# A change to a kernel

A Trainium2 kernel in raw Bass. Each change is traced through the code before it is run; then its result is given, and at the end why.

## The inputs

From the reference program:

~~~python
D_MODEL = 1024
BATCH = 1
SEQ = 256
DEPTH = 2
N_A_LAYERS = DEPTH // 2
N_B_LAYERS = DEPTH - N_A_LAYERS
SSM_EXPAND = 2
D_INNER = SSM_EXPAND * D_MODEL
SSM_HEAD_DIM = 64
SSM_HEADS = D_INNER // SSM_HEAD_DIM
SSM_GROUPS = 4
SSM_STATE = 128
CONV_WIDTH = 4
CHUNK = 256
CONV_DIM = D_INNER + 2 * SSM_GROUPS * SSM_STATE
SSM_IN_DIM = D_INNER + CONV_DIM + SSM_HEADS
MLA_HEADS = 16
QK_NOPE = 64
QK_ROPE = 32
V_HEAD = 64
Q_LORA = 384
KV_LORA = 256
ROPE_BASE = 10000.0
Q_BLOCK = 128
MLA_IN_DIM = Q_LORA + MLA_HEADS * V_HEAD
EPS = 1e-6
MIX_WIDTH = D_MODEL
ATT_WIDTH = MIX_WIDTH // 2
FOURIER_WIDTH = MIX_WIDTH - ATT_WIDTH
N_HEADS = 8
HEAD_DIM = ATT_WIDTH // (2 * N_HEADS)
V_HEAD_DIM = 2 * HEAD_DIM
N_FGROUPS = 4
FGROUP_DIM = FOURIER_WIDTH // N_FGROUPS
IN_COLS = 3 * ATT_WIDTH + FOURIER_WIDTH
D_FF = ((8 * D_MODEL + 3 * 256 - 1) // (3 * 256)) * 256
LN_EPS = 1e-5
SUBLN_EPS = 1e-5
ALPHA = (2.0 * DEPTH) ** 0.25
BETA = (8.0 * DEPTH) ** -0.25
LAMBDA_STD = 0.1
def setup_inputs(seed=0):
    out = dict(first_inputs(seed))
    for name, value in second_inputs(seed + 1).items():
        if name != "x":
            out[name + "_2"] = value
    return out
def setup_inputs(seed=0):
    import zlib
    import numpy as np
    out = dict(_drawn_inputs(seed))
    spreads = {}
    factors = {'g_pre': 4.7,
     'ssm_conv_b': 4.995,
     'ssm_g_out': 7.182,
     'kv_g_in': 8.0,
     'kv_g_latent': 8.0,
     'mla_g_q': 8.0,
     'g_final': 5.251,
     'ln_in_g_2': 5.166,
     'ln_in_b_2': 3.84,
     'lam_params_2': 2.725,
     'subln_g_2': 40.258,
     'b_f_2': 35.855,
     'ln1_g_2': 3.946,
     'ln1_b_2': 3.719,
     'ln2_g_2': 3.865,
     'ln2_b_2': 10.217}
    for name, (base, spread) in spreads.items():
        noise = np.random.default_rng([zlib.crc32(name.encode()), seed]).standard_normal(out[name].shape)
        drawn = base * np.exp(spread * noise) if base else spread * noise
        out[name] = __import__('jax').numpy.asarray(drawn.astype(out[name].dtype))
    for name, factor in factors.items():
        out[name] = (out[name] * factor).astype(out[name].dtype)
    return out
~~~

## The kernel

This version passes the check below. Parts that the changes do not touch are left out, as marked.

~~~python
import math
from contextlib import ExitStack
import numpy as np
import concourse.bass as bass
from concourse import mybir
F32 = mybir.dt.float32
F32R = mybir.dt.float32r
I32 = mybir.dt.int32
ACT = mybir.ActivationFunctionType
ALU = mybir.AluOpType
AX = mybir.AxisListType.X
P = 128
S = 256
T = S // P
# ... lines 15 to 17 left out
D_INNER, SSM_HEADS, SSM_GROUPS, SSM_STATE, SSM_HD = 2048, 32, 4, 128, 64
CONV_DIM, CONV_W = D_INNER + 2 * SSM_GROUPS * SSM_STATE, 4
HPG = SSM_HEADS // SSM_GROUPS
# ... lines 21 to 33 left out
NEG, BIG = -1e30, 3e38
# ... lines 35 to 49 left out
Q_ROTATED_AT = {0: (1, 0), 1: (1, 1), 4: (2, 0), 5: (2, 1)}
def unit_plan():
    plan = [("bc", i) for i in range(4)] + [("xs", i) for i in range(8)]
    plan += [("z", i) for i in range(8)] + [("ssm_out", i) for i in range(8)]
    plan += [("ckv", 0), ("cq", 0), ("cq", 1), ("gate", 0), ("gate", 1), ("kv_up", 0), ("uq", 0)]
    plan += [("uq", 1), ("kv_up", 1), ("uq", 2), ("gate", 2), ("gate", 3)]
    plan += [("mla_out", i) for i in range(4)]
    for l in range(DEPTH):
        plan += [("vu", l, 0), ("vu", l, 1)] + [("qk", l, i) for i in QK_ORDER]
        plan += [("vu", l, 2), ("vu", l, 3)]
        plan += [("w_o", l, i) for i in (2, 3, 0, 1)]
        for j in range(FF_UNITS + 2):
            if j < FF_UNITS:
                plan += [("gu", l, j, 0), ("gu", l, j, 1)]
# ... lines 64 to 70 stand in the diff
INTER_AT = 1
def score_bank_uses():
    uses = [("pair", 0), ("pair", 1)]
    for p in range(PAIRS):
        if p % 4 == INTER_AT:
            uses += [("inter", p // 4)]
        if p + 2 < PAIRS:
            uses += [("pair", p + 2)]
    return uses
X_USES = score_bank_uses()
X_USE = {use: n for n, use in enumerate(X_USES)}
WHOLE_FROM = ("ssm_out", 1)
GAINED = {("ckv", 0): ("kv_g", 0, 8, KV_LORA)}
for _i in range(2):
# ... lines 85 to 130 left out
for _name, _w in (("ident", P), ("tri", P), ("mask3", 3 * P), ("causal", 3 * P), ("dist", T * S),
# ... lines 132 to 145 left out
def build(nc, x, wstream, tables, vecs, rows, pos, wsmall, wf, params, out):
    with ExitStack() as ctx:
        def sb(name, shape, dt=F32):
            return ctx.enter_context(nc.sbuf_tensor(name, shape, dt))
        def sem(name):
            return ctx.enter_context(nc.semaphore(name))
        raw = sb("raw", [P, RAW, UW])
        whi = sb("whi", [P, SPL, UW], F32R)
        wlo = sb("wlo", [P, SPL, UW], F32R)
        ahi = sb("ahi", [P, KT, S], F32R)
        alo = sb("alo", [P, KT, S], F32R)
        bhi = sb("bhi", [P, KT, S], F32R)
        blo = sb("blo", [P, KT, S], F32R)
        res = sb("res", [P, T, D])
        tab = sb("tab", [P, TAB_W])
        vec = sb("vec", [P, VEC_W])
        row = sb("row", [P, ROW_W])
        wst = sb("wst", [P, KT, P], F32R)
        wst4 = wst[:, :, :].rearrange("p k (a b c) -> p k a b c", a=2, b=2)
        par = sb("par", [P, 2, 2, D])
        ones = sb("ones", [P, P])
        neghalf = sb("neghalf", [P, 16])
        posi = sb("posi", [P, T], I32)
        posf = sb("posf", [P, T])
        trig = sb("trig", [P, 6, T, HR])
        small = sb("small", [P, 960])
        arena = sb("arena", [P, 13312])
        ps = ctx.enter_context(nc.psum_tensor("ps", [P, 8, 512], F32))
        G = [ps[:, i, :] for i in range(4)]
        X = [ps[:, 4 + i, :] for i in range(2)]
# ... lines 176 to 187 left out
        ident = const("ident")
        tri = const("tri")
# ... lines 190 to 200 left out
        clx = small[:, at[0] - 320:at[0] - 192].rearrange("p (t r h) -> p t r h", t=T, r=2)
        ncl, ex, earg = sp[2], sp[3], sp[4][:, 0:32]
# ... lines 203 to 208 left out
        dcf = scal(2 * 2)
        oss = scal(2 * NH)
        ors = scal(2 * NH)
        bst = scal(24)
        mv = scal(4)
        half_scale = scal(T)
        zb = arena[:, 0:4096].rearrange("p (t c) -> p t c", t=T)
        xsb = arena[:, 4096:8192].rearrange("p (t c) -> p t c", t=T)
        cbm = arena[:, 8192:9728].rearrange("p (g c) -> p g c", g=SSM_GROUPS)
        bct = arena[:, 9728:11776].rearrange("p (k c) -> p k c", k=8)
        mring = arena[:, 9728:9728 + MR * S].rearrange("p (r c) -> p r c", r=MR)
        xer = arena[:, 11264:12288].rearrange("p (r c) -> p r c", r=2)
        yin = arena[:, 12288:12800]
        dxr = par[:, 1].rearrange("p r (t c) -> p r t c", t=T)
# ... lines 223 to 230 stand in the diff
        xsf = arena[:, 1024:2048].rearrange("p (r k c) -> p r k c", r=2, k=2)
        conv = arena[:, 3072:4096].rearrange("p (r c) -> p r c", r=4)
        qb = arena[:, 0:3072].rearrange("p (t c) -> p t c", t=T)
        kb = arena[:, 3072:6144].rearrange("p (t c) -> p t c", t=T)
        vb = arena[:, 6144:8192].rearrange("p (t c) -> p t c", t=T)
        gb = arena[:, 8192:10240].rearrange("p (t c) -> p t c", t=T)
        xn1 = arena[:, 6144:8192].rearrange("p (t c) -> p t c", t=T)
        cn = arena[:, 10240:10752].rearrange("p (t c) -> p t c", t=T)
        qn = arena[:, 10752:11520].rearrange("p (t c) -> p t c", t=T)
        qkr = arena[:, 10240:11264].rearrange("p (r c) -> p r c", r=2)
        smr = arena[:, 11264:12032].rearrange("p (r c) -> p r c", r=2)
        ptr = arena[:, 12032:12800].rearrange("p (r c) -> p r c", r=2)
        rtmp = arena[:, 12800:13312]
        qkt = arena[:, 0:2048].rearrange("p (k c) -> p k c", k=8)
# ... lines 245 to 263 left out
        w_loaded = [sem(f"w_loaded{i}") for i in range(RAW)]
        w_hi, w_lo_v, w_lo_p, w_used = sem("w_hi"), sem("w_lo_v"), sem("w_lo_p"), sem("w_used")
        par_in = [sem("par_in0"), sem("par_in1")]
        tp_full = sem("tp_full")
        tp_hi = sem("tp_hi")
        tp_v, tp_a = sem("tp_v"), sem("tp_a")
        dve_step, act_step, pool_step = sem("dve_step"), sem("act_step"), sem("pool_step")
        const_set = sem("const_set")
        sq_done = sem("sq_done")
        rs_done = sem("rs_done")
        xn_done = sem("xn_done")
        neg_a = sem("neg_a")
        dt_psum, dt_exp, dt_pre, dt_done = sem("dt_psum"), sem("dt_exp"), sem("dt_pre"), sem("dt_done")
        cum_psum, cum_done, cumt_psum = sem("cum_psum"), sem("cum_done"), sem("cumt_psum")
        conv_step = sem("conv_step")
        tap_done, conv_done, conv_act = (sem("tap_done"), sem("conv_done"),
                                                  sem("conv_act"))
        cb_psum, cb_done = sem("cb_psum"), sem("cb_done")
        clh_hi, clh_done, ex_done, bc_psum, e_done, m_done = (
            sem("clh_hi"), sem("clh_done"), sem("ex_done"), sem("bc_psum"), sem("e_done"), sem("m_done"))
        xdt_done, xe_done, int_psum, int_read = (
            sem("xdt_done"), sem("xe_done"), sem("int_psum"), sem("int_read"))
        y_head, dx_done, y_raw, z_copied, z_silu = (
            sem("y_head"), sem("dx_done"), sem("y_raw"), sem("z_copied"), sem("z_silu"))
        y_gated, y_norm = sem("y_gated"), sem("y_norm")
        acc_psum, acc_read, lead_t0 = sem("acc_psum"), sem("acc_read"), sem("lead_t0")
        ckv_psum, gate_done = (sem("ckv_psum"), sem("gate_done"))
        gate_tanh, half_done = sem("gate_tanh"), sem("half_done")
        kv_read, uq_read, part_psum = sem("kv_read"), sem("uq_read"), sem("part_psum")
        ckv_read, cn_done, qn_done = sem("ckv_read"), sem("cn_done"), sem("qn_done")
        trig_pre, trig_sin, trig_done = sem("trig_pre"), sem("trig_sin"), sem("trig_done")
        q_rope, k_rope = sem("q_rope"), sem("k_rope")
        s_psum, s_max, p_done = sem("s_psum"), sem("s_max"), sem("p_done")
        o_psum, o_gated = sem("o_psum"), sem("o_gated")
        r_final = sem("r_final")
        qk_done, v_done, u_done = (sem("qk_done"), sem("v_done"), sem("u_done"))
        ds_psum, ds_max, dp_done, da_done = sem("ds_psum"), sem("ds_max"), sem("dp_done"), sem("da_done")
# ... lines 301 to 314 left out
            def until(self, name, ahead=AHEAD):
                while self.n < min(UNIT[name] + 1 + ahead, NU):
                    self.one(self.n)
                    self.n += 1
# ... lines 319 to 351 left out
        def _(pe):
# ... lines 353 to 364 left out
            def tile_products(name, t, ah, al, kts, nks, width, banks, first, last):
# ... lines 366 to 370 left out
                for i, k in enumerate(kts):
# ... lines 372 to 376 left out
                    for b in range(nb):
                        c = slice(b * cw, (b + 1) * cw)
                        pe.matmul(banks[b][:, 0:cw], h_, wh[:, i, c], start=st, stop=False,
                                  skip_group_check=True)
                        pe.matmul(banks[b][:, 0:cw], h_, wl[:, i, c], start=False, stop=False,
                                  skip_group_check=True)
                    for b in range(nb):
                        c = slice(b * cw, (b + 1) * cw)
                        mm = pe.matmul(banks[b][:, 0:cw], l_, wh[:, i, c], start=False,
                                       stop=last and i == nks - 1, skip_group_check=True)
# ... lines 387 to 391 left out
            def turned(name, ah, al, bank, when=None):
# ... lines 393 to 395 left out
                for c in range(2):
                    o = bank[:, c * S:(c + 1) * S]
                    cc = slice(c * P, (c + 1) * P)
                    for k in range(KT):
# ... lines 400 to 403 left out
                        pe.matmul(o, wh[:, k, cc], ah[:, k, :], start=(k == 0), stop=False,
                                  skip_group_check=True)
                        pe.matmul(o, wh[:, k, cc], al[:, k, :], start=False, stop=False,
                                  skip_group_check=True)
                        mm = pe.matmul(o, wl[:, k, cc], ah[:, k, :], start=False, stop=(k == KT - 1),
                                       skip_group_check=True)
# ... lines 410 to 415 left out
            def turn_pair(name, src, c0, n=2):
                bank = fill(name)
                for k in range(n):
                    for t in range(T):
                        tr = pe.transpose(bank[:, k * S + t * P:k * S + (t + 1) * P],
                                          src[:, t, c0 + k * P:c0 + (k + 1) * P], ident)
                tr.then_inc(tp_full, 1)
            def narrow(out, ah, al, c):
                for k in range(KT):
                    pe.matmul(out, wst[:, k, c:c + 64], ah[:, k, :], start=(k == 0), stop=False,
                              skip_group_check=True)
                    mm = pe.matmul(out[0:32], wst[:, k, c:c + 32], al[:, k, :], start=False,
                                   stop=(k == KT - 1), skip_group_check=True)
                return mm
            def keep_busy(bank, n):
                for _ in range(n):
                    pe.matmul(bank, ones[:, :], ones[:, :].unsqueeze(1).to_broadcast([P, 4, P]),
                              start=True, stop=True)
            def narrow_turn(bank, c0):
                for t in range(T):
                    tr = pe.matmul(bank[:, c0 + t * 32:c0 + (t + 1) * 32], cumt[:, t * P:(t + 1) * P],
                                   const("ident2")[0:64, :], start=True, stop=True, skip_group_check=True)
# ... lines 438 to 441 left out
            for t in range(T):
                pe.wait_ge(xn_done, t + 1)
                for j in range(4):
                    bank = bank_of(FILL["x", j])
                    for k in range(2):
                        tr = pe.transpose(bank[:, k * S + t * P:k * S + (t + 1) * P],
                                          xn[:, t, (2 * j + k) * P:(2 * j + k + 1) * P], ident)
# ... lines 449 to 451 left out
            def xs_turn(i):
                pe.wait_ge(conv_act, 2 * (4 + i) + 2)
                bank = fill(("xs", i))
                for t in range(T):
                    for k in range(2):
                        tr = pe.transpose(bank[:, t * S + k * P:t * S + (k + 1) * P],
                                          xsf[:, i % 2, k, t * P:(t + 1) * P], ident)
                tr.then_inc(tp_full, 1)
            def group_products(g):
                if g < 2:
                    pe.wait_ge((cum_done, clh_done)[g], 1)
                else:
                    pe.wait_ge(cb_done, g - 1)
                pe.matmul(X[g % 2][:, 0:S], bct[:, g, 0:P], bct[:, 4 + g, :], start=True, stop=True,
                          skip_group_check=True)
                pe.matmul(X[g % 2][:, S:S + P], bct[:, g, P:S], bct[:, 4 + g, P:S], start=True,
                          stop=True, skip_group_check=True).then_inc(cb_psum, 1)
# ... lines 469 to 471 left out
            for i in range(12):
# ... lines 473 to 483 left out
                if i == CUM_AT:
                    pe.wait_ge(tab_in, 16)
                    pe.wait_ge(dt_done, 1)
                    pe.matmul(X[0][:, 0:64], tri, dta, start=True, stop=True,
                              skip_group_check=True)
                    pe.matmul(X[0][:, 64:96], ones[:], dta[:, 0:32], start=True, stop=True,
                              skip_group_check=True).then_inc(cum_psum, 1)
                if i == CUM_AT + 1:
                    pe.wait_ge(cum_done, 1)
                    for t in range(T):
                        tr = pe.transpose(X[1][0:64, t * P:(t + 1) * P], clx[:, t, :, :], ident)
# ... lines 495 to 504 left out
            def z_piece(q, k):
# ... lines 506 to 518 left out
                l_ = alo[:, 4 * i + k, t * P:(t + 1) * P]
                pe.matmul(bank, h_, wh[:, k, :], start=(i == 0 and k == 0), stop=False,
                          skip_group_check=True)
                pe.matmul(bank, h_, wl[:, k, :], start=False, stop=False, skip_group_check=True)
                mm = pe.matmul(bank, l_, wh[:, k, :], start=False, stop=(i == 1 and k == 3),
                               skip_group_check=True)
                if t == 1 and k == 3:
                    mm.then_inc(w_used, 1)
            def z_half(q):
                for k in range(4):
                    z_piece(q, k)
            def score_bank(use):
                n = X_USE[use]
                if n < 2:
                    pe.wait_ge(cb_done, 3 + n)
# ... lines 534 to 540 stand in the diff
            def cum_rows(p):
# ... lines 542 to 553 stand in the diff
                pe.wait_ge(xe_done, g + 1)
                pe.matmul(bank, cbm[:, g, P:S], xer[:, g % 2, :], start=True, stop=True
                          ).then_inc(int_psum, 1)
            YB = [[G[2], G[3]], [TP[0], TP[1]]]
            def scan_head(h):
                g = h // HPG
                if h % HPG == 0:
                    pe.wait_ge(xdt_done, T * (g + 1))
                    if g == 0:
                        pe.wait_ge(conv_done, 24)
                    if g >= 2:
                        pe.wait_ge(y_raw, T * (g - 1))
                pe.wait_ge(m_done, h + 1)
                m = mring[:, h % MR, :]
                o = slice(h % HPG * SSM_HD, (h % HPG + 1) * SSM_HD)
                xc = slice(h * SSM_HD, (h + 1) * SSM_HD)
                b0, b1 = YB[g % 2]
                pe.matmul(b0[:, o], m[:, 0:P], xsb[:, 0, xc], start=True, stop=True,
                          skip_group_check=True)
                pe.matmul(b1[:, o], m[:, P:S], xsb[:, 1, xc], start=True, stop=True,
                          skip_group_check=True).then_inc(y_head, 1)
            def y_turn(g):
                pe.wait_ge(y_raw, T * SSM_GROUPS)
                pe.wait_ge(y_norm, T * g + T)
                for j in range(2):
                    turn_pair(("y", g, j), zb, g * GW + 2 * j * P)
            cum_rows(0)
            cum_rows(1)
            z_half(0)
            xs_turn(6)
            z_half(1)
            z_half(2)
            xs_turn(7)
            z_half(3)
            pe.wait_ge(tp_a, emptied(FILL["xs", 7])[1])
            for p in range(PAIRS):
                if p % 4 == INTER_AT:
                    inter(p // 4)
                if p + 2 < PAIRS:
                    cum_rows(p + 2)
                z_piece(4 + p // 2, 2 * (p % 2))
                scan_head(2 * p)
                scan_head(2 * p + 1)
                z_piece(4 + p // 2, 2 * (p % 2) + 1)
            z_half(12)
            z_half(13)
# ... lines 600 to 606 stand in the diff
                s_ = first_half_ready(name)
                c = slice(b * 512, (b + 1) * 512)
                for i, k in enumerate(kts):
                    rest_ready(name, (i + 1) * D)
                    wh = whi[:, s_, i * D:(i + 1) * D][:, c]
                    wl = wlo[:, s_, i * D:(i + 1) * D][:, c]
                    h_ = ah[:, k, t * P:(t + 1) * P]
                    l_ = al[:, k, t * P:(t + 1) * P]
                    pe.matmul(bank, h_, wh, start=first and i == 0, stop=False, skip_group_check=True)
                    pe.matmul(bank, h_, wl, start=False, stop=False, skip_group_check=True)
                    mm = pe.matmul(bank, l_, wh, start=False, stop=last and i == len(kts) - 1,
                                   skip_group_check=True)
                return mm
            def acc_tail(stage, names, n0, ah_of, between):
# ... lines 621 to 644 left out
            def turn_tile(name, t, half_ready):
                for b in range(2):
                    half_ready(b)
                    bank = fill((*name, t, b))
                    for k in range(4):
                        c = (4 * b + k) * P
                        tr = pe.transpose(bank[:, k * P:(k + 1) * P], res[:, t, c:c + P], ident)
# ... lines 652 to 706 left out
            def part(n):
# ... lines 708 to 742 left out
                pe.matmul(G[2 + t], ah[:, ka, tt], whi[:, s_, cc], start=first, stop=False,
                          skip_group_check=True)
                pe.matmul(G[2 + t], ah[:, ka, tt], wlo[:, s_, cc], start=False, stop=False,
                          skip_group_check=True)
                mm = pe.matmul(G[2 + t], al[:, ka, tt], whi[:, s_, cc], start=False, stop=stop,
                               skip_group_check=True)
# ... lines 749 to 752 left out
            def mla_turn(h):
# ... lines 754 to 759 left out
                for t in range(T):
                    pe.transpose(bank[0:QKD, t * P:(t + 1) * P], qb[:, t, hc], ident)
                for t in range(T):
                    tr = pe.transpose(bank[0:QKD, S + t * P:S + (t + 1) * P], kb[:, t, hc], ident)
                tr.then_inc(tp_full, 1)
            def mla_scores(h):
# ... lines 766 to 771 left out
                pe.matmul(X[h % 2][:, 0:S], r[:, P:S], r[:, S:2 * S], start=True, stop=True,
                          skip_group_check=True)
                pe.matmul(X[h % 2][:, S:S + P], r[:, 0:P], r[:, S:S + P], start=True, stop=True,
                          skip_group_check=True).then_inc(s_psum, 1)
            def mla_pt(h):
                pe.wait_ge(p_done, h + 1)
                bank = fill(("pt", h))
                for b in range(3):
                    tr = pe.transpose(bank[:, b * P:(b + 1) * P], smr[:, h % 2, b * P:(b + 1) * P],
                                      ident)
                tr.then_inc(tp_full, 1)
            def mla_pv(h):
# ... lines 784 to 794 left out
                pe.matmul(G[b][:, o], r[:, 2 * P:3 * P], vb[:, 0, vc], start=True, stop=True,
                          skip_group_check=True)
                pe.matmul(G[b + 1][:, o], r[:, 0:P], vb[:, 0, vc], start=True, stop=False,
                          skip_group_check=True)
                mm = pe.matmul(G[b + 1][:, o], r[:, P:2 * P], vb[:, 1, vc], start=False, stop=True,
                               skip_group_check=True)
# ... lines 801 to 865 left out
            for l in range(DEPTH):
# ... lines 867 to 882 left out
                def side_piece(n):
# ... lines 884 to 904 left out
                    for j, (a, b) in enumerate(steps):
                        mm = pe.matmul(o, a, b, start=(first and j == 0), stop=(last and j == 2),
                                       skip_group_check=True)
                    if done:
                        mm.then_inc(w_used, 1)
                def diff_scores(h):
# ... lines 911 to 917 left out
                    for t in range(T):
                        for c in range(2):
                            n = 2 * h + c
                            rr = slice(n % 4 * HD, (n % 4 + 1) * HD)
                            mm = pe.matmul(X[c][:, t * S:(t + 1) * S],
                                           qkt[rr, n // 4, t * P:(t + 1) * P], qkt[rr, 4 + n // 4, :],
                                           start=True, stop=True, skip_group_check=True)
                            if t == T - 1:
                                mm.then_inc(ds_psum, 1)
                def fourier(kind, g):
                    cs, ss = (const(n_).rearrange("p (k c) -> p k c", k=T) for n_ in ("cos_s", "sin_s"))
                    bank = FB[g]
                    if kind == "pq":
# ... lines 931 to 934 left out
                        for q, m in enumerate((cs, ss)):
                            for k in range(T):
                                mm = pe.matmul(bank[:, q * S:q * S + HF],
                                               u2[:, k, g * GD:(g + 1) * GD], m[:, k, 0:HF],
                                               start=(k == 0), stop=(k == T - 1),
                                               skip_group_check=True)
                    else:
                        pe.wait_ge(f_copied, NG * l + copied_count(g))
                        gc = slice(g * GD, (g + 1) * GD)
                        for out, ws, at in ((bank[:, 0:HF], (cw[:, 0, gc], cw[:, 1, gc]), slice(0, HF)),
                                            (bank[:, HF:S], (cw[:, 0, gc], wfs[:, gc]), slice(HF - 2, 0, -1))):
                            for q in range(2):
                                mm = pe.matmul(out, ws[q], pqr[:, g % 2, q, at], start=(q == 0), stop=(q == 1),
                                               skip_group_check=True)
                    mm.then_inc(f_full, 1)
                def diff_pt(h):
                    pe.wait_ge(da_done, NH * l + h + 1)
                    bank = fill(("dpt", l, h))
                    for k in range(T):
                        for t in range(T):
                            tr = pe.transpose(bank[:, k * S + t * P:k * S + (t + 1) * P],
                                              dar[:, h % 2, t, k * P:(k + 1) * P], ident)
                    tr.then_inc(tp_full, 1)
                def diff_pv(h):
                    wait_emptied(pe, FILL["dpt", l, h])
                    o = slice(h * VD, (h + 1) * VD)
                    for t in range(T):
                        for k in range(T):
                            mm = pe.matmul(G[2 + t][:, o],
                                           dpt[:, h % 2, k * S + t * P:k * S + (t + 1) * P],
                                           v2[:, k, o], start=(k == 0), stop=(k == T - 1),
                                           skip_group_check=True)
# ... lines 967 to 1049 left out
        def _(act):
# ... lines 1051 to 1123 left out
            def dt_exps():
                act.wait_ge(row_in, 16)
                act.activation(acoef, rowv("a_log"), ACT.Exp).then_inc(neg_a, 1)
                act.wait_ge(dt_pre, 1)
                act.activation(sp[1], sp[0], ACT.Exp, scale=-1.0).then_inc(dt_exp, 1)
            def angles():
# ... lines 1130 to 1133 left out
                act.activation(lamv[:, 4:8], lamv[:, 0:4], ACT.Exp).then_inc(lam_exp, 1)
            def last_taps(i):
                made(act, ("bc", i) if i < 4 else ("xs", i - 4))
                for n in (2 * i, 2 * i + 1):
# ... lines 1138 to 1140 left out
                    act.activation(conv[:, n % 4, :], G[i % 4][:, n % 2 * S:(n % 2 + 1) * S], ACT.Identity,
                                   bias=vcol("conv_b", ct), scale=vcol("conv_w", CONV_W * ct + 3)
# ... lines 1143 to 1158 left out
            for i in range(12):
# ... lines 1160 to 1166 left out
                    dt_exps()
                if i == CUM_AT + 1:
                    act.wait_ge(cumt_psum, 1)
                    act.copy(clh[0:64, :], X[1][0:64, 0:S]).then_inc(clh_hi, 1)
                if i >= 1:
                    conv_silu(2 * i - 2)
                    conv_silu(2 * i - 1)
                if i >= 7:
                    xs_out(i - 7)
            conv_silu(22)
            conv_silu(23)
            xs_out(5)
            def z_copy(c):
                made(act, ("z", 2 * c + 1))
                for t in range(T):
                    act.copy(zb[:, t, c * GW:(c + 1) * GW], G[t]).then_inc(z_copied, 1)
            def decays(p):
                act.wait_ge(bc_psum, p + 1)
# ... lines 1185 to 1196 stand in the diff
            act.activation(ex[:, 32:64], clx[:, 1, 0, :], ACT.Exp).then_inc(ex_done, 1)
            decays(0)
            decays(1)
            split.until(("z", 1))
# ... lines 1201 to 1207 stand in the diff
                    z_copy(1)
                if p in Z_SPLITS:
                    split.until(("z", Z_SPLITS[p]))
            act.wait_ge(z_copied, T * 2)
            def silu_z(c):
                for t in range(T):
                    z_ = zb[:, t, c * GW:(c + 1) * GW]
                    if c == 2:
                        made(act, ("z", 5))
                    act.activation(z_, (z_, z_, G[t], G[2 + t])[c], ACT.Silu).then_inc(z_silu, 1)
            def squares_y(g):
                squares(N_Y + g, lambda t: zb[:, t, g * GW:(g + 1) * GW], GW,
                        lambda t: act.wait_ge(y_gated, T * g + t + 1))
            def y_hi(g):
# ... lines 1222 to 1296 left out
            def mla_exp(h):
                act.wait_ge(s_max, h + 1)
                r, m = smr[:, h % 2, :], nmax[:, 2 * (h % 2):2 * (h % 2) + 2]
                act.activation(r[:, 0:S], r[:, 0:S], ACT.Exp, bias=m[:, 1:2], scale=-1.0,
                               accum_out=psm[:, MH + h:MH + h + 1])
                act.activation(r[:, S:S + P], r[:, S:S + P], ACT.Exp, bias=m[:, 0:1], scale=-1.0,
# ... lines 1303 to 1347 left out
            for l in range(DEPTH):
# ... lines 1349 to 1377 left out
                def probs(n):
# ... lines 1379 to 1381 left out
                    for t in range(T):
                        s_ = (h * 2 + c) * T + t
                        ins = act.activation(dpr[:, h % 2, c, t, :], dsr[:, n % 2, t, :], ACT.Exp,
                                             bias=m[:, t:t + 1], scale=-1.0,
                                             accum_out=dsum[:, s_:s_ + 1])
                    ins.then_inc(dp_done, 1)
                def fourier_out(kind, g):
# ... lines 1389 to 1394 left out
                    else:
                        act.activation(bhi[:, 4 + g, :], FB[g][:, 0:S], ACT.Identity,
                                       bias=vcol("b_f", 4 * l + g)).then_inc(fy_hi, 1)
# ... lines 1398 to 1456 left out
        def _(dve):
# ... lines 1458 to 1462 left out
            def split_one(u):
                dve.wait_ge(w_hi, u + 1)
                if UNITS[u] in GAINED:
                    gain, g0, n, w = GAINED[UNITS[u]]
                    for k in range(n):
                        c = slice(k * w, (k + 1) * w)
                        ins = dve.scalar_tensor_tensor(wlo[:, u % SPL, c], raw[:, u % RAW, c],
                                                       vcol(gain, g0 + k), whi[:, u % SPL, c].bitcast(F32),
                                                       ALU.mult, ALU.subtract)
# ... lines 1472 to 1476 left out
                dve.tensor_tensor(wlo[:, u % SPL, c], raw[:, u % RAW, c],
                                  whi[:, u % SPL, c].bitcast(F32), ALU.subtract).then_inc(w_lo_v, 1)
                if u >= UNIT[WHOLE_FROM]:
# ... lines 1480 to 1482 left out
                    dve.tensor_tensor(wlo[:, u % SPL, c], raw[:, u % RAW, c],
                                      whi[:, u % SPL, c].bitcast(F32), ALU.subtract).then_inc(w_lo_p, 1)
            split = Splitter(dve, split_one)
            def halves_lo(name, hi, lo, k0, gain=None, n=2, also=None):
# ... lines 1487 to 1489 left out
                if gain is None:
                    ins = dve.tensor_tensor(lo[:, k0:k0 + n, :],
                                            bank[:, 0:n * S].rearrange("p (k c) -> p k c", k=n),
                                            hi[:, k0:k0 + n, :].bitcast(F32), ALU.subtract)
                else:
                    for h_, l_, k_, g_, i_ in [(hi, lo, k0, *gain)] + (also or []):
                        for k in range(n):
                            ins = dve.scalar_tensor_tensor(
                                l_[:, k_ + k, :], bank[:, k * S:(k + 1) * S], vcol(g_, i_ + k),
                                h_[:, k_ + k, :].bitcast(F32), ALU.mult, ALU.subtract)
# ... lines 1500 to 1512 left out
            def trig_first():
# ... lines 1514 to 1522 left out
                link(dve.tensor_scalar(turns, turns, magic, None, ALU.subtract))
# ... lines 1524 to 1538 left out
            def trig_second():
# ... lines 1540 to 1544 left out
                for l in range(DEPTH):
                    link(dve.tensor_scalar(lamv[:, 8 + l:9 + l], lamv[:, 5 + 2 * l:6 + 2 * l],
                                           lamv[:, 4 + 2 * l:5 + 2 * l], -lambda_init(l),
                                           ALU.subtract, ALU.add))
# ... lines 1549 to 1583 left out
                for k in (2, 1, 0):
                    for n in (2 * i, 2 * i + 1):
                        ct = 16 + n if n < 8 else n - 8
                        if k < 2:
                            dve.wait_ge(conv_step, 4 * i + 2 * (1 - k) + n % 2 + 1)
                        acc = conv[:, n % 4, 3 - k:S]
                        src = G[i % 4][:, n % 2 * S:n % 2 * S + S - 3 + k]
                        dve.scalar_tensor_tensor(acc, src, vcol("conv_w", CONV_W * ct + k), acc,
                                                 ALU.mult, ALU.add
                                                 ).then_inc(conv_step if k else conv_done, 1)
            def decay_inputs():
                dve.wait_ge(cum_psum, 1)
                for r in range(2):
                    ins = dve.tensor_copy(clx[:, :, r, :], X[0][:, 0:64].rearrange("p (t h) -> p t h", t=T))
# ... lines 1598 to 1606 stand in the diff
                dve.tensor_copy(idr[32:64, :], ident[32:64, 32:64]).then_inc(cum_done, 1)
            def decay_lows():
                dve.wait_ge(clh_hi, 1)
                dve.tensor_tensor(clh[32:64, :], X[1][32:64, 0:S], clh[32:64, :].bitcast(F32), ALU.subtract
                                  ).then_inc(clh_done, 1)
            def group_masks(g):
                dve.wait_ge(cb_psum, g + 1)
                dve.tensor_tensor(cbm[:, g, :], X[g % 2][:, 0:384], const("mask3"), ALU.mult
                                  ).then_inc(cb_done, 1)
            for i in range(12):
                split.until(("bc", i) if i < 4 else ("xs", i - 4))
                convolve(i)
                if i == DT_AT + 1:
                    dt_first()
                if i == DT_AT + 2:
                    dt_ratio()
                if i == DT_AT + 3:
                    dt_series()
                if i == DT_AT + 4:
                    dt_second()
                if i == CUM_AT:
                    decay_inputs()
                if i == CUM_AT + 1:
                    decay_lows()
                if i in (CB_AT, CB_AT + 1):
                    group_masks(2 * (i - CB_AT))
# ... lines 1633 to 1641 stand in the diff
                bank = X[X_USE["inter", g] % 2]
                dve.tensor_tensor(yin.rearrange("p (h w) -> p h w", w=SSM_HD),
                                  bank.rearrange("p (h w) -> p h w", w=SSM_HD),
                                  ex[:, 32 + g * HPG:32 + (g + 1) * HPG].unsqueeze(2).to_broadcast(
                                      [P, HPG, SSM_HD]), ALU.mult).then_inc(int_read, 1)
                dve.wait_ge(int_read, g + 1)
                dve.wait_ge(dx_done, T * (g + 1))
                link(dve.tensor_tensor(dxr[:, g % 2, 1, :], dxr[:, g % 2, 1, :], yin, ALU.add))
            def y_out(g):
                dve.wait_ge(y_head, (g + 1) * HPG)
                b = ((G[2], G[3]), (TP[0], TP[1]))[g % 2]
                for t in range(T):
                    dve.tensor_tensor(xsb[:, t, g * GW:(g + 1) * GW], b[t], dxr[:, g % 2, t, :], ALU.add
                                      ).then_inc(y_raw, 1)
            for h in range(4):
                mixw(h)
            split.until(("z", 1))
            for p in range(PAIRS):
                if p >= 2:
                    mixw(2 * p)
                    mixw(2 * p + 1)
                if p % 4 == INTER_AT + 1:
                    carry(p // 4)
                if p % 4 == 0 and p >= 4:
                    y_out(p // 4 - 1)
                if p in Z_SPLITS:
                    split.until(("z", Z_SPLITS[p]))
            y_out(SSM_GROUPS - 1)
            def gate_y(g):
                c = slice(g * GW, (g + 1) * GW)
                for t in range(T):
                    dve.wait_ge(z_silu, T * g + t + 1)
                    dve.wait_ge(y_raw, T * g + t + 1)
                    dve.tensor_tensor(zb[:, t, c], zb[:, t, c], xsb[:, t, c], ALU.mult
                                      ).then_inc(y_gated, 1)
            def norm_y(g):
                c = slice(g * GW, (g + 1) * GW)
                for t in range(T):
# ... lines 1680 to 1714 left out
            def tile_lo(name, t):
                for b in range(2):
# ... lines 1717 to 1719 left out
                    dve.tensor_tensor(alo[a], TP[f % 2].rearrange("p (k c) -> p k c", k=4),
                                      ahi[a].bitcast(F32), ALU.subtract).then_inc(tp_v, 1)
# ... lines 1722 to 1759 left out
            def rotate(xa, xb_, t, heads):
                cos = trig[:, 4, t, :].unsqueeze(1).to_broadcast([P, heads, HR])
                sin = trig[:, 5, t, :].unsqueeze(1).to_broadcast([P, heads, HR])
# ... lines 1763 to 1767 left out
                dve.tensor_tensor(xa, xa, a, ALU.subtract)
# ... lines 1769 to 1773 left out
            for t in range(T):
                kd = kb[:, t, :].rearrange("p (h w) -> p h w", w=QKD)
                kr = krope[:, t * ROPE:(t + 1) * ROPE].rearrange("p (h w) -> p h w", h=1)
                dve.tensor_copy(kd[:, :, NOPE:QKD], kr.to_broadcast([P, MH, ROPE])).then_inc(k_rope, 1)
# ... lines 1778 to 1792 left out
            def mla_max(h):
# ... lines 1794 to 1797 left out
                for c, m in ((slice(0, S), 1), (slice(S, S + P), 0)):
                    ins = dve.tensor_tensor_reduce(r[:, c], X[h % 2][:, c], const("causal")[:, c],
                                                   -scale, BIG, ALU.add, ALU.min, nm[:, m:m + 1])
# ... lines 1801 to 1820 left out
            def gate_o(q, t):
# ... lines 1822 to 1825 left out
                r_ = prc[:, MH * t + 4 * q:MH * t + 4 * q + 4].unsqueeze(2).to_broadcast([P, 4, VH])
# ... lines 1827 to 1868 left out
            def centre(n, t):
                link(dve.scalar_tensor_tensor(xsum[:, t, :], xsum[:, t, :], mv[:, 2 * t:2 * t + 1],
                                              par[:, (n + 1) % 2, 0, :], ALU.subtract, ALU.mult))
# ... lines 1872 to 1912 left out
            for l in range(DEPTH):
# ... lines 1914 to 1921 left out
                def scores_max(n):
# ... lines 1923 to 1926 left out
                    for t in range(T):
                        ins = dve.tensor_tensor_reduce(
                            dsr[:, n % 2, t, :], X[n % 2][:, t * S:(t + 1) * S],
                            const("dist")[:, t * S:(t + 1) * S], -dscale * 2.0 ** -(h + 1), BIG, ALU.add, ALU.min,
# ... lines 1931 to 1945 left out
                def fourier_lo(g):
                    dve.wait_ge(fy_hi, NG * l + g + 1)
                    dve.scalar_tensor_tensor(blo[:, 4 + g, :], FB[g][:, 0:S], vcol("b_f", 4 * l + g),
                                             bhi[:, 4 + g, :].bitcast(F32), ALU.add, ALU.subtract
# ... lines 1950 to 1966 left out
                for t in range(T):
                    dve.wait_ge(do_psum, NH * (l + 1))
                    o_ = od[:, t, :].rearrange("p (h w) -> p h w", w=VD)
                    link(dve.tensor_tensor(
                        o_, G[2 + t].rearrange("p (h w) -> p h w", w=VD),
                        drc.rearrange("p (h c t) -> p h c t", c=2, t=T)[:, :, 0, t].unsqueeze(2).to_broadcast([P, NH, VD]), ALU.mult))
# ... lines 1973 to 1975 left out
                for t in range(T):
# ... lines 1977 to 1980 left out
                    dve.tensor_tensor(
                        o_, o_, ors[:, NH * t:NH * t + NH].unsqueeze(2).to_broadcast([P, NH, VD]),
# ... lines 1983 to 2044 left out
        def _(pool):
# ... lines 2046 to 2050 left out
            def split_one(u):
# ... lines 2052 to 2055 left out
                pool.tensor_tensor(wlo[:, u % SPL, c], raw[:, u % RAW, c],
                                   whi[:, u % SPL, c].bitcast(F32), ALU.subtract).then_inc(w_lo_p, 1)
# ... lines 2058 to 2076 left out
            link(pool.tensor_tensor(wsm[:, :, 32:64], wsm[:, :, 32:64],
                                    vcol("kv_g", 0, KT).unsqueeze(2).to_broadcast([P, KT, 32]), ALU.mult))
            wsm4 = wsm.rearrange("p k (a c) -> p k a c", a=2)
            link(pool.tensor_copy(wst4[:, :, :, 0, :], wsm4))
            pool.tensor_tensor(wst4[:, :, :, 1, :], wsm4, wst4[:, :, :, 0, :].bitcast(F32),
                               ALU.subtract).then_inc(ws_done, 1)
            def by_head(ap):
                return ap.rearrange("p (h w) -> p h w", w=SSM_HD)
            def per_head(col):
                return col.unsqueeze(2).to_broadcast([P, HPG, SSM_HD])
            def inputs_of(g):
# ... lines 2088 to 2090 left out
                pool.wait_ge(ex_done, 1)
                if g >= 2:
                    pool.wait_ge(y_raw, T * (g - 1))
                    pool.wait_ge(int_psum, g - 1)
                c = slice(g * GW, (g + 1) * GW)
                for t in range(T):
                    pool.tensor_tensor(by_head(dxr[:, g % 2, t, :]), by_head(xsb[:, t, c]),
                                       per_head(rowv("d_skip")[:, g * HPG:(g + 1) * HPG]), ALU.mult
                                       ).then_inc(dx_done, 1)
                for t in range(T):
                    pool.wait_ge(dx_done, T * g + t + 1)
                    pool.tensor_tensor(by_head(xsb[:, t, c]), by_head(xsb[:, t, c]),
                                       per_head(dt[:, t * 32 + g * HPG:t * 32 + (g + 1) * HPG]), ALU.mult
                                       ).then_inc(xdt_done, 1)
                pool.wait_ge(xdt_done, T * g + 1)
                pool.tensor_tensor(by_head(xer[:, g % 2, :]), by_head(xsb[:, 0, c]),
                                   per_head(ex[:, g * HPG:(g + 1) * HPG]), ALU.mult).then_inc(xe_done, 1)
# ... lines 2108 to 2114 stand in the diff
            split.until(("z", 3))
            inputs_of(3)
            split.until(("z", 5))
            for g in range(SSM_GROUPS):
                root(N_Y + g, GW)
            split.until(WHOLE_FROM, -1)
            root(N_H, D)
            root(N_CKV, KV_LORA)
            root(N_CQ, Q_LORA)
            for t in range(T):
                pool.wait_ge(sq_done, T * N_F + t + 1)
                a = ssq[:, 2 * N_F + t:2 * N_F + t + 1]
                pool.tensor_scalar(a, a, LN_EPS / D, LN_EPS * EPS, ALU.mult, ALU.add).then_inc(rs_done, 1)
                root_ln(0, (t,))
# ... lines 2129 to 2142 left out
def shape_tables():
# ... lines 2144 to 2147 left out
    tri = (i[:, None] <= i[None, :]).astype(np.float32)
    put("ident", np.eye(P, dtype=np.float32))
    put("tri", tri)
    put("ident2", np.tile(np.eye(32, dtype=np.float32), (4, 1)))
    put("mask3", np.concatenate([tri, np.ones((P, P), np.float32), tri], 1))
    neg = np.where(i[:, None] >= i[None, :], 0.0, NEG).astype(np.float32)
# ... lines 2154 to 2245 left out
~~~

## The check

Each version is built for the chip and then run in the instruction-level simulator with its race detector on. The run must end, and the outputs must be finite and agree with the reference within bounds. A version can fail by a data race, a semaphore race, a deadlock, NaN or inf, wrong values, a read of memory that it has not written, or a refusal by the build. The simulator fills memory that was never written with NaN and refuses most reads of bytes that still belong to an earlier tile. The race detector takes semaphore waits and drains, with what follows from them, as order. Queue order serves between TensorE's matmuls and transposes, except in the row-tile case below; on another engine it does not order a compute instruction's write after an earlier compute instruction's read, whatever the distance. It also counts as data races, when nothing orders them, two engines on one PSUM bank and 32-partition quadrant, reads included; two matmuls from different row tiles of one tiling mode into one bank and quadrant; and two Pool instructions in which different Q7 cores both read or both write the same 16 partitions, the cores being counted from each operand's start partition. A wait on an engine's compute instruction covers its earlier compute instructions. Most reads of SBUF or PSUM bytes last written under another tensor's name are refused, padding included.

## Change 1, to the kernel above

~~~diff
--- before.py
+++ after.py
@@ -64,7 +64,7 @@
             if j >= 2:
                 plan += [("down", l, j - 2)]
     return plan
-Z_SPLITS = {1: 2, 5: 3, 9: 4, 13: 5}
+Z_SPLITS = {3: 2, 6: 3, 9: 4, 13: 5}
 Z_COPY_AT = 9
 PAIRS = SSM_HEADS // 2
 MR = 6
@@ -223,8 +223,6 @@
         cumt = sb("cumt", [64, S])
         clh = sb("clh", [P, S], F32R)
         idr = sb("idr", [P, 32], F32R)
-        idf = sb("idf", [P, P], F32R)
-        later = sb("later", [P, S], F32R)
         wsm = arena[:, 4096:4608].rearrange("p (k c) -> p k c", k=KT)
         xn = arena[:, 0:2048].rearrange("p (t c) -> p t c", t=T)
         junk = arena[:, 8192:10240].rearrange("p (t c) -> p t c", t=T)
@@ -534,7 +532,7 @@
                 else:
                     kind, i = X_USES[n - 2]
                     if kind == "pair":
-                        pe.wait_ge(e_done, 2 * (i + 1))
+                        pe.wait_ge(m_done, 2 * (i + 1))
                     else:
                         pe.wait_ge(int_read, i + 1)
                 return X[n % 2]
@@ -542,12 +540,10 @@
                 bank = score_bank(("pair", p))
                 if p == 0:
                     pe.wait_ge(clh_done, 1)
-                pe.matmul(bank, idf[:, :], later[:, :].unsqueeze(1).to_broadcast([P, 2, S]),
-                          start=True, stop=False, skip_group_check=True)
                 for j in range(2):
                     mm = pe.matmul(bank[:, j * S:(j + 1) * S],
                                    idr[:, 2 * p + j:2 * p + j + 1].to_broadcast([P, P]), clh[:, :],
-                                   start=False, stop=True, skip_group_check=True)
+                                   start=True, stop=True, skip_group_check=True)
                 mm.then_inc(bc_psum, 1)
             def inter(g):
                 bank = score_bank(("inter", g))
@@ -600,7 +596,7 @@
             y_turn(0)
             z_half(14)
             z_half(15)
-            pe.wait_ge(e_done, SSM_HEADS)
+            pe.wait_ge(m_done, SSM_HEADS)
             pe.wait_ge(int_read, SSM_GROUPS)
             y_turn(1)
             def half_products(name, t, b, ah, al, kts, bank, first, last):
@@ -1185,12 +1181,9 @@
                 bank = X[X_USE["pair", p] % 2]
                 for j in range(2):
                     h = 2 * p + j
-                    if h >= MR:
-                        act.wait_ge(y_head, h - MR + 1)
                     for t in range(T):
-                        ins = act.activation(mring[:, h % MR, t * P:(t + 1) * P],
-                                             bank[:, j * S + t * P:j * S + (t + 1) * P], ACT.Exp,
-                                             bias=ncl[:, t * 32 + h:t * 32 + h + 1])
+                        e_ = bank[:, j * S + t * P:j * S + (t + 1) * P]
+                        ins = act.activation(e_, e_, ACT.Exp, bias=ncl[:, t * 32 + h:t * 32 + h + 1])
                     ins.then_inc(e_done, 1)
             act.wait_ge(cb_psum, SSM_GROUPS)
             act.activation(ex[:, 0:32], earg, ACT.Exp)
@@ -1201,7 +1194,6 @@
             xs_out(6)
             xs_out(7)
             z_copy(0)
-            split.until(("z", Z_SPLITS[1]))
             for p in range(2, PAIRS):
                 decays(p)
                 if p == Z_COPY_AT:
@@ -1598,9 +1590,6 @@
                 link(ins)
                 dve.tensor_scalar(ncl, X[0][:, 0:64], -1.0, None, ALU.mult)
                 dve.tensor_tensor(earg, X[0][:, 64:96], clx[:, 0, 0, :], ALU.subtract)
-                dve.tensor_copy(idf[:, :], ident)
-                for t in range(T):
-                    dve.tensor_scalar(later[:, t * P:(t + 1) * P], tri, 1.0, -NEG, ALU.subtract, ALU.mult)
                 dve.tensor_copy(idr[0:32, :], ident[0:32, 0:32])
                 dve.tensor_copy(idr[64:P, :], ident[64:P, 0:32])
                 dve.tensor_copy(clh[64:P, :], ident[64:P, 0:1].to_broadcast([64, S]))
@@ -1633,9 +1622,12 @@
                     group_masks(2 * (i - CB_AT) + 1)
             def mixw(h):
                 dve.wait_ge(e_done, h + 1)
+                if h >= MR:
+                    dve.wait_ge(y_head, h - MR + 1)
+                e_ = X[X_USE["pair", h // 2] % 2][:, h % 2 * S:(h % 2 + 1) * S].rearrange("p (t c) -> p t c", t=T)
                 m = mring[:, h % MR, :].rearrange("p (t c) -> p t c", t=T)
                 c = cbm[:, h // HPG, :].rearrange("p (b c) -> p b c", b=3)[:, 0:3:2, :]
-                dve.tensor_tensor(m, m, c, ALU.mult).then_inc(m_done, 1)
+                dve.scalar_tensor_tensor(m, e_, BIG, c, ALU.min, ALU.mult).then_inc(m_done, 1)
             def carry(g):
                 dve.wait_ge(ex_done, 1)
                 dve.wait_ge(int_psum, g + 1)
@@ -2108,7 +2100,7 @@
             for i in range(12):
                 split.until(("bc", i) if i < 4 else ("xs", i - 4))
             inputs_of(0)
-            split.until(("z", 1))
+            split.until(("z", 0))
             inputs_of(1)
             split.until(("z", 2))
             inputs_of(2)
~~~

### Trace

1. The diff, in order.
- `Z_SPLITS` moves the splits of z units 2 and 3 from p=1, 5 to p=3, 6 (read by ScalarE and VectorE).
- SBUF tensors `idf` and `later` go.
- `score_bank` replaces `e_done` by `m_done` as the release of a pair's bank, X[0] or X[1].
- `cum_rows` loses the matmul of `later`, and the row matmuls get `start=True`.
- The wait before `y_turn(1)` becomes `m_done >= 32`.
- `decays` writes Exp in place in the X bank instead of `mring`, and loses its `y_head` wait.
- ScalarE loses one early `split.until`.
- VectorE loses the writes of `idf` and `later`.
- `mixw` gains the `y_head` wait, reads the X bank, and does min with `BIG`, then times `cbm`.
- Pool splits to ("z", 0) instead of ("z", 1) before `inputs_of(1)`.

2. Removed names. Does a reader of `idf` or `later` remain? Their writes sat in `decay_inputs` and their only printed reader was the deleted matmul. `idr` and `clh` are still written there. `cum_done` stays on the last copy. Space shrinks, so no sum is needed.

3. Accumulation flags in `cum_rows`. Head j=0 writes columns 0:256 with `start=True`, and j=1 writes 256:512 of the same bank with `start=True`. The second clears the written-bits of the bank, but the first is already complete in one matmul and nothing accumulates onto it later. The Trainium skill's PSUM page says that only bits are cleared, not data. The values stand.

4. Masking. Formerly `later` added -1e30 where tri is 0, so Exp gave 0 there. Now Exp sees the positive difference in the masked triangle and can reach inf. In `mixw`, `ALU.min` with 3e38 makes that finite, and `cbm` blocks 0 and 2 were multiplied by `mask3`, whose parts 0 and 2 are tri, so the product there is 0. Blocks picked by `[:, 0:3:2, :]` match t=0 and t=1. An inf could stand in PSUM between the two, but it cannot reach `mring`. Whether the inputs drive it that far is not shown, as the lines that form `dta` are left out.

5. Operand rules for `mixw`. Output `mring` is SBUF fp32, `e_` is PSUM fp32, and `c` is SBUF: one tensor input from PSUM, which VectorE may take. Shapes are [128, 2, 128] for all three. ScalarE reads and writes fp32 in PSUM, also legal.

6. Ring reuse of `mring`, MR=6. `mixw(6)` waits `y_head >= 1`, which `scan_head(0)` raises after reading slot 0. `mixw(31)` waits for 26, from `scan_head(25)`, whose slot is 25 % 6 = 1 = 31 % 6. ScalarE no longer touches `mring`, so its removed wait has moved with the writer.

7. Bank reuse across uses. The list is pair0, pair1, pair2, inter0, pair3, pair4 and so on. pair2 takes X[0] and waits `m_done >= 2`, after `mixw(1)` has read it. inter0 takes X[1] and waits `m_done >= 4`. pair3 takes X[0] and waits `m_done >= 6`, set by `mixw(5)`. pair4 takes X[1] and waits `int_read >= 1`. So TensorE against the readers is closed. After the last pairs, `m_done >= 32` and `int_read >= 4` stand before `y_turn(1)`.

8. Cycle check. Does the later release lock the queues? PE at p=0 needs `m_done` 2, and VectorE runs `mixw(0..3)` before its loop on ScalarE's `decays(0)` and `decays(1)`. PE at p=1 needs `m_done` 6: `decays(2)` needs `bc_psum` 3, given at PE p=0, and `mixw(4)`, `mixw(5)` need no `y_head`. VectorE p=3 needs `y_head` 1 and 2, given at PE p=0. A middle trip: VectorE p=8, `mixw(16)`, needs `y_head` 11, from PE p=5; PE p=6 asks pair8 to follow the use two before it, inter1 or a pair no later than 7. Last: `mixw(31)` needs 26, from PE p=12. No cycle appears.

9. Splits. The body of `Splitter.one` and the value of `AHEAD` are left out, as is the start of `z_piece`. PE takes z unit 2 from p=0, while ScalarE's until(("z", 1)) precedes its loop; it reaches unit 2 if `AHEAD` is at least 1. That cannot be settled from printed lines, and no verdict rests on it.

10. Concurrency inside one bank. A pair puts both heads in one 512-column bank: head 2p in columns 0:256 and head 2p+1 in 256:512. In `decays`, `ins.then_inc(e_done, 1)` fires once per head. For p=0: ScalarE finishes head 0, `e_done` becomes 1, and it starts head 1's two Exps, reading and writing X[0] columns 256:512. `mixw(0)` does `dve.wait_ge(e_done, h + 1)`, so a wait for 1, and then reads X[0] columns 0:256. Is anything holding either back?

11. ScalarE's waits in `decays(0)` are on `bc_psum >= 1` only; between j=0 and j=1 there is none, and nothing waits for `m_done`. VectorE's wait for 1 covers head 0's Exps alone. The columns are disjoint, but both accesses cover all 128 partitions of bank 4. The PSUM page says that ScalarE and VectorE on one bank and quadrant collide even at disjoint columns. The stated check counts the same. The old code had VectorE read `mring` in SBUF here, so the per-head count was harmless then.

12. Other trips. At p=2, `mixw(4)` waits 5 while ScalarE may be on head 5 in the same X[0]. At p=15, `mixw(30)` waits for 31 with head 31's Exps unordered; its `y_head >= 25` wait orders nothing with them. For odd heads the wait covers both heads of the pair, so `mixw(1)` is clean. The other bank's next pair is separate.

13. Weighing. Masking, flags, ring, TensorE release and queue order hold by steps 3 to 8. The split order is open but secondary. The even head's read of X beside the odd head's Exp is unordered in every pair from the first one on, before any output exists. The forecast is a data race by PSUM bank conflict between ScalarE and VectorE.

Verdict before the run: it fails with a data race (chance of passing: 10 in 100).

### Result

The version produced NaN or inf.

~~~text
NonfiniteError: dt.float32@ps_set+2048:[[4096, 128], [1, 128]]_acted has 6298 nonfinite elements, 38.43994140625%
~~~

## Why change 1 failed

Another version passed the same check. Against the failing version (the hunks that bear on the fault; 3 others are left out):

~~~diff
--- before.py
+++ after.py
@@ -277,8 +277,8 @@
         tap_done, conv_done, conv_act = (sem("tap_done"), sem("conv_done"),
                                                   sem("conv_act"))
         cb_psum, cb_done = sem("cb_psum"), sem("cb_done")
-        clh_hi, clh_done, ex_done, bc_psum, e_done, m_done = (
-            sem("clh_hi"), sem("clh_done"), sem("ex_done"), sem("bc_psum"), sem("e_done"), sem("m_done"))
+        clh_hi, clh_done, ex_done, bc_psum, bounded, e_done, m_done = (
+            sem("clh_hi"), sem("clh_done"), sem("ex_done"), sem("bc_psum"), sem("bounded"), sem("e_done"), sem("m_done"))
         xdt_done, xe_done, int_psum, int_read = (
             sem("xdt_done"), sem("xe_done"), sem("int_psum"), sem("int_read"))
         y_head, dx_done, y_raw, z_copied, z_silu = (
@@ -1177,14 +1177,14 @@
                 for t in range(T):
                     act.copy(zb[:, t, c * GW:(c + 1) * GW], G[t]).then_inc(z_copied, 1)
             def decays(p):
-                act.wait_ge(bc_psum, p + 1)
+                act.wait_ge(bounded, p + 1)
                 bank = X[X_USE["pair", p] % 2]
                 for j in range(2):
                     h = 2 * p + j
                     for t in range(T):
                         e_ = bank[:, j * S + t * P:j * S + (t + 1) * P]
                         ins = act.activation(e_, e_, ACT.Exp, bias=ncl[:, t * 32 + h:t * 32 + h + 1])
-                    ins.then_inc(e_done, 1)
+                ins.then_inc(e_done, 1)
             act.wait_ge(cb_psum, SSM_GROUPS)
             act.activation(ex[:, 0:32], earg, ACT.Exp)
             act.activation(ex[:, 32:64], clx[:, 1, 0, :], ACT.Exp).then_inc(ex_done, 1)
@@ -1620,14 +1620,22 @@
                 if i in (CB_AT, CB_AT + 1):
                     group_masks(2 * (i - CB_AT))
                     group_masks(2 * (i - CB_AT) + 1)
-            def mixw(h):
-                dve.wait_ge(e_done, h + 1)
-                if h >= MR:
-                    dve.wait_ge(y_head, h - MR + 1)
-                e_ = X[X_USE["pair", h // 2] % 2][:, h % 2 * S:(h % 2 + 1) * S].rearrange("p (t c) -> p t c", t=T)
-                m = mring[:, h % MR, :].rearrange("p (t c) -> p t c", t=T)
-                c = cbm[:, h // HPG, :].rearrange("p (b c) -> p b c", b=3)[:, 0:3:2, :]
-                dve.scalar_tensor_tensor(m, e_, BIG, c, ALU.min, ALU.mult).then_inc(m_done, 1)
+            def pair_bank(p):
+                return X[X_USE["pair", p] % 2].rearrange("p (j t c) -> p j t c", j=2, t=T)
+            def bound(p):
+                dve.wait_ge(bc_psum, p + 1)
+                own = clx[:, :, 0, 2 * p:2 * p + 2].rearrange("p t h -> p h t").unsqueeze(3)
+                dve.tensor_tensor(pair_bank(p), pair_bank(p), own.to_broadcast([P, 2, T, P]), ALU.min
+                                  ).then_inc(bounded, 1)
+            def mixw(p):
+                dve.wait_ge(e_done, p + 1)
+                if p >= MR // 2:
+                    dve.wait_ge(y_head, 2 * p + 2 - MR)
+                r = 2 * p % MR
+                m = mring[:, r:r + 2, :].rearrange("p j (t c) -> p j t c", t=T)
+                c = cbm[:, p // 4, :].rearrange("p (b c) -> p b c", b=3)[:, 0:3:2, :]
+                dve.tensor_tensor(m, pair_bank(p), c.unsqueeze(1).to_broadcast([P, 2, T, P]), ALU.mult
+                                  ).then_inc(m_done, 1)
             def carry(g):
                 dve.wait_ge(ex_done, 1)
                 dve.wait_ge(int_psum, g + 1)
@@ -1645,13 +1653,17 @@
                 for t in range(T):
                     dve.tensor_tensor(xsb[:, t, g * GW:(g + 1) * GW], b[t], dxr[:, g % 2, t, :], ALU.add
                                       ).then_inc(y_raw, 1)
-            for h in range(4):
-                mixw(h)
+            bound(0)
+            bound(1)
+            mixw(0)
+            mixw(1)
             split.until(("z", 1))
+            bound(2)
             for p in range(PAIRS):
                 if p >= 2:
-                    mixw(2 * p)
-                    mixw(2 * p + 1)
+                    mixw(p)
+                if 3 <= p + 1 < PAIRS:
+                    bound(p + 1)
                 if p % 4 == INTER_AT + 1:
                     carry(p // 4)
                 if p % 4 == 0 and p >= 4:
~~~

The message names the output of an activation: `ps` from element 2048, 128 partitions by 128 columns. With 512 elements per bank that is bank 4, X[0], columns 0:128, so j=0 and t=0 in `decays`, likely of pair 0. Of 16384 elements 6298 are nonfinite, fewer than the 8128 of the strictly masked triangle.

The change dropped the matmul of `later`, which put -1e30 there before Exp. Now `act.activation(e_, e_, ACT.Exp` takes a positive difference of cumulative decays, and above about 88.7 fp32 overflows to inf. `ALU.min` with `BIG` comes one instruction too late: the check also forbids inf on the way.

The repair's `bound` takes the minimum with `own` from `clx`, and `decays` waits for `bounded`. With the bias `ncl`, the exponent is then at most about 0. Causal entries are already there, since the decay only accumulates, so this removes the overflow itself.

For the inf alone, likely only the checker objects: by the code, min makes it 3e38 and the zero of `cbm` makes it 0. The chip was not run.

The trace in hindsight. Step 4 went wrong. It saw that Exp "can reach inf", then closed on "it cannot reach `mring`", treating only what reaches `mring` as checked, though the check lists "NaN or inf" as a failure without limiting it to the outputs. Step 13 then counted masking as sound. The printed code showed the danger: the removed `later` existed to send these entries to -1e30, and a new `ALU.min` with `BIG = 3e38` serves only if its input may exceed that bound. Size could not be computed, but this was strong evidence of overflow.

The race of steps 10 to 12 has support in the code: `e_done` rose per head while the other head's Exps used the same bank and quadrants, and the PSUM page counts this as a collision, harmful on a chip. No run shows it; the reported stop was the inf. The passing version does not have it: `ins.then_inc(e_done, 1)` now stands after both heads, and `mixw(p)` waits `p + 1`. The counts in steps 7, 8 and 12 recompute correctly.

To carry over. When a mask moves from before an Exp to after it, bound the exponent over the masked entries too; a clamp after the Exp does not stop a check that inspects the activation's own output.
